# A change to a kernel

A Trainium2 kernel in raw Bass. Each change is traced through the code before it is run; then its result is given, and at the end why.

## The inputs

From the reference program:

~~~python
D_MODEL = 1024
BATCH = 1
SEQ = 256
DEPTH = 2
HEAD_DIM = 64
H_A = 8
KV_RANK = 128
H_IDX = 8
D_IDX = 64
TOPK_MAX = 256
H_B = 8
Q_BLOCK = 128
N_BUCKETS = 32
T5_MAX_DIST = 128
G_C = 8
CHUNK = 128
C_WIDTH = G_C * HEAD_DIM
G_D = 8
D_WIDTH = G_D * HEAD_DIM
CONV_W = 3
D_FF = 2816
N_EVEN = (DEPTH + 1) // 2
N_ODD = DEPTH // 2
ALPHA = (2.0 * DEPTH) ** 0.25
BETA = (8.0 * DEPTH) ** -0.25
LN_EPS = 1e-5
EVEN_WIDTHS = (H_A * HEAD_DIM, KV_RANK, H_IDX * D_IDX, D_IDX, H_IDX,
               H_B * HEAD_DIM, H_B * HEAD_DIM, H_B * HEAD_DIM, H_B)
ODD_WIDTHS = (C_WIDTH, C_WIDTH, D_WIDTH, D_WIDTH, D_WIDTH)
EVEN_PROJ = sum(EVEN_WIDTHS)
ODD_PROJ = sum(ODD_WIDTHS)
EVEN_MIX = H_A * HEAD_DIM + H_B * HEAD_DIM
ODD_MIX = C_WIDTH + D_WIDTH
F32 = jnp.float32
N_MIXERS = 4
GRID_W = 64
MEM_LEN = 256
NORM_EPS = 1e-6
ATT_HEADS = 16
ATT_KV_HEADS = 4
ATT_HEAD_DIM = D_MODEL // ATT_HEADS
ATT_Q_W = ATT_HEADS * ATT_HEAD_DIM
ATT_KV_W = ATT_KV_HEADS * ATT_HEAD_DIM
WINDOW = 128
def setup_inputs(seed=0):
    out = dict(first_inputs(seed))
    for name, value in second_inputs(seed + 1).items():
        if name != "x":
            out[name + "_2"] = value
    return out
def setup_inputs(seed=0):
    import zlib
    import numpy as np
    out = dict(_drawn_inputs(seed))
    spreads = {}
    factors = {'od_sgu_g': 25.086,
     'a_sink_2': 8.0,
     'b_lb_logits_2': 8.0,
     'ffn_conv_b_2': 3.322,
     'od_sgu_b': 2.695}
    for name, (base, spread) in spreads.items():
        noise = np.random.default_rng([zlib.crc32(name.encode()), seed]).standard_normal(out[name].shape)
        drawn = base * np.exp(spread * noise) if base else spread * noise
        out[name] = jnp.asarray(drawn.astype(out[name].dtype))
    for name, factor in factors.items():
        out[name] = (out[name] * factor).astype(out[name].dtype)
    return out
~~~

## The kernel

This version passes the check below. Parts that the changes do not touch are left out, as marked.

~~~python
from contextlib import ExitStack
import numpy as np
import concourse.bass as bass
from concourse import mybir
F32 = mybir.dt.float32
F32R = mybir.dt.float32r
BF16 = mybir.dt.bfloat16
I32 = mybir.dt.int32
ALU = mybir.AluOpType
ACT = mybir.ActivationFunctionType
AX = mybir.AxisListType
ALPHA = 4.0 ** 0.25
# ... lines 13 to 16 left out
NRAW = 3
NSPLIT = 3
ARENA = 14270
def schedule():
    s, first, fills = [], {}, []
    def add(name, n, w=2048, at=0, ends=None, key=None):
        first[key or name] = len(s)
        ends = ends or [1] * n
        s.extend((name, at + i, w, ends[i]) for i in range(n))
    def ffn(k, kind, layer):
        up, down = ("up1", "down1") if kind == 1 else ("up2", "down2")
        first["ffn", k] = len(s)
# ... lines 29 to 53 left out
    add("wa_q", 3, at=1, key="wa_p")
# ... lines 55 to 61 left out
    add("hg_v", 3, at=1, ends=[1, 1, 2], key="hg_w")
    add("hg_t", 16)
    add("hg_o", 2, at=4)
# ... lines 65 to 68 left out
    return s, first, fills
SCHED, FIRST, FILL = schedule()
# ... lines 71 to 96 left out
CC = {}
# ... lines 98 to 103 left out
PC = {}
# ... lines 105 to 112 left out
        self.sem, self.n = sem, 0
# ... lines 114 to 116 left out
class Arena:
    def __init__(self, ar):
        self.ar, self.at = ar, 0
    def __call__(self, n):
        a = self.at
        self.at += n
        assert self.at <= ARENA, self.at
# ... lines 124 to 130 left out
def program(nc, T, out):
    with ExitStack() as ctx:
        pe, ve, ac, po, sp = nc.tensor, nc.vector, nc.scalar, nc.gpsimd, nc.sync
# ... lines 134 to 139 left out
        raw = [sb(f"raw{i}", [128, 2048]) for i in range(NRAW)]
        whi = [sb(f"whi{i}", [128, 2048], F32R) for i in range(NSPLIT)]
        wlo = [sb(f"wlo{i}", [128, 2048], F32R) for i in range(NSPLIT)]
        XS = sb("XS", [128, 8, 512], F32R)
        MS = sb("MS", [128, 12, 512], F32R)
        xn = sb("xn", [128, 2, 1024])
# ... lines 146 to 155 left out
        bank = [ctx.enter_context(nc.psum_tensor(f"ps{i}", [128, 512], F32)) for i in range(8)]
# ... lines 157 to 177 left out
        d_out = sem("d_out")
        w_land = [sem(f"w_land{r}") for r in range(NRAW)]
        d_w0, w_hi0, w_lo0 = sem("d_w0"), sem("w_hi0"), sem("w_lo0")
        w_hi, w_lo_p, w_lo_v, w_done = sem("w_hi"), sem("w_lo_p"), sem("w_lo_v"), sem("w_done")
        dv, aa, pp = mark("dv"), mark("aa"), mark("pp")
# ... lines 183 to 185 left out
        x_tp, x_hi, x_lo = mark("x_tp"), mark("x_hi"), mark("x_lo")
        cb_in = mark("cb_in")
        half = mark("half")
        nv, nr, ly, tp = mark("nv"), mark("nr"), mark("ly"), mark("tp")
        xh, xs0, xs1, xr, sq = mark("xh"), mark("xs0"), mark("xs1"), mark("xr"), mark("sq")
        g_tp, g_cp = mark("g_tp"), mark("g_cp")
        ms_hi, ms_lo = mark("ms_hi"), mark("ms_lo")
        a_sc, a_mx, a_ex, a_nm, a_tn, a_va = (mark("a_" + k) for k in ("sc", "mx", "ex", "nm", "tn", "va"))
        a_pt = [mark("a_pt0"), mark("a_pt1")]
        def load(m):
            name, i, w, _ = SCHED[m]
            o = m - NRAW
            if o >= 0:
                if o not in PLACE:
                    sp.wait_ge(w_done, DONE[o])
                else:
                    if POOLT[o]:
                        sp.wait_ge(w_lo_p, LOP[o])
                    if not POOLT[o] or SHARED[o]:
                        sp.wait_ge(w_lo_v, LOV[o])
            if m == 0:
                sp.dma_start(raw[0][:, 0:1024], T[name][i][:, 0:1024]).then_inc(d_w0, 16)
                sp.dma_start(raw[0][:, 1024:2048], T[name][i][:, 1024:2048]).then_inc(w_land[0], 16)
                return
            sp.dma_start(raw[m % NRAW][:, 0:w], T[name][i]).then_inc(w_land[m % NRAW], 16)
        def landed(engine, m):
            engine.wait_ge(w_land[m % NRAW], 16 * (m // NRAW + 1))
        def parts_of(m):
            return whi[PLACE[m] % NSPLIT], wlo[PLACE[m] % NSPLIT]
        def high_part(m):
            if m in PLACE:
# ... lines 217 to 223 stand in the diff
                landed(ac, m)
                if p >= NSPLIT:
                    ac.wait_ge(w_done, DONE[SPLIT[p - NSPLIT]])
                ac.activation(parts_of(m)[0][:, 0:w], raw[m % NRAW][:, 0:w], ACT.Copy).then_inc(w_hi)
        def low_part_pool(m):
            if m in PLACE and POOLT[m]:
                r, (hi, lo), w = raw[m % NRAW], parts_of(m), SCHED[m][2]
                po.wait_ge(w_hi, PLACE[m] + 1)
                for a in range(0, w // 2 if SHARED[m] else w, 512):
                    c = slice(a, a + 512)
                    ins = po.tensor_tensor(lo[:, c], r[:, c], hi[:, c].bitcast(F32), ALU.subtract)
                ins.then_inc(w_lo_p)
        def low_part_dve(m):
            if m in PLACE and (not POOLT[m] or SHARED[m]):
# ... lines 238 to 244 stand in the diff
                    return
                ve.wait_ge(w_hi, PLACE[m] + 1)
                c = slice(w // 2 if SHARED[m] else 0, w)
                ve.tensor_tensor(lo[:, c], r[:, c], hi[:, c].bitcast(F32), ALU.subtract).then_inc(w_lo_v)
        ahead = {"act": 0, "pool": 0, "dve": 0, "sp": 0}
        def act_weights(m):
            while ahead["act"] <= min(m, NTILE - 1):
                high_part(ahead["act"])
                ahead["act"] += 1
        def pool_weights(m):
            while ahead["pool"] <= min(m, NTILE - 1):
                low_part_pool(ahead["pool"])
                ahead["pool"] += 1
        def dve_weights(m):
            while ahead["dve"] <= min(m, NTILE - 1):
                low_part_dve(ahead["dve"])
                ahead["dve"] += 1
        def sp_weights(m):
            while ahead["sp"] <= min(m, NTILE - 1):
                load(ahead["sp"])
                ahead["sp"] += 1
        def weights(m):
            if POOLT[m]:
                pe.wait_ge(w_lo_p, LOP[m])
            if not POOLT[m] or SHARED[m]:
                pe.wait_ge(w_lo_v, LOV[m])
# ... lines 271 to 285 stand in the diff
                    c = slice(1024 * i + 128 * k, 1024 * i + 128 * k + 128)
                    pe.matmul(d, hi[:, c], S[:, k, 0:256], start=(k == 0), stop=False)
                    pe.matmul(d, hi[:, c], S[:, k, 256:512], start=False, stop=False)
# ... lines 289 to 294 stand in the diff
            times = SCHED[tiles[-1]][3]
            got = [(i,) + parts_of(m) for i, m in enumerate(tiles)]
            seen = -1
            whole = list(range((n + 511) // 512))
            for tt in range(2):
                if times < 4:
                    parts = [(got, whole)]
                elif tt == 0:
                    parts = [(got[:-1], whole), (got[-1:], [0]), (got[-1:], [1])]
                else:
                    parts = [(got, [0]), (got, [1])]
                for some, hs in parts:
                    for i, hi, lo in some:
                        if i > seen:
                            weights(tiles[i])
                            seen = i
                        for j in range(per):
                            k = ks[i * per + j]
                            ready(k, tt)
                            sh = S[:, k, 128 * tt:128 * tt + 128]
                            sl = S[:, k, 256 + 128 * tt:384 + 128 * tt]
                            begin = first and i == 0 and j == 0
                            end = last and i == len(got) - 1 and j == per - 1
                            for p, (x, w) in enumerate(((sh, hi), (sh, lo), (sl, hi))):
                                for h in hs:
                                    ins = pe.matmul(accs[tt][h][:, 0:c], x, w[:, n * j + c * h:n * j + c * h + c],
                                                    start=(begin and p == 0), stop=(end and p == 2))
                    if times == 4 and len(hs) == 1:
                        ins.then_inc(w_done)
                if times == 2 or (times == 1 and tt == 1):
                    ins.then_inc(w_done)
        def output(m0, K, ready):
            n = K // 2
            for i in range(n - 2):
                accumulate([m0 + i], MS, [2 * i, 2 * i + 1], 1024, accs, ready, i == 0, False)
            accumulate([m0 + n - 2, m0 + n - 1], MS, list(range(K - 4, K)), 1024, accs, ready, False, True)
        def ms_ready(base, place=lambda k: k):
            return lambda k, tt: pe.wait_ge(ms_lo.sem, base + place(k) + 1)
        def xs_both(n):
            def ready(k):
                if k % 4 == 0:
                    pe.wait_ge(xs0.sem, 2 * n + k // 4 + 1)
                    pe.wait_ge(xs1.sem, 2 * n + k // 4 + 1)
            return ready
        def xs_half(n):
            return lambda k, tt: pe.wait_ge((xs1 if tt else xs0).sem, 2 * n + (2 if tt else k // 4 + 1))
        def no_wait(k, tt=0):
            return None
        def ms_high(chunk, src):
            ac.activation(MS[:, chunk, 0:256], src, ACT.Copy).then_inc(ms_hi.up())
        def ms_low(chunk, src):
            ve.wait_ge(ms_hi.sem, ms_lo.n + 1)
            ve.tensor_tensor(MS[:, chunk, 256:512], src, MS[:, chunk, 0:256].bitcast(F32),
                             ALU.subtract).then_inc(ms_lo.up())
# ... lines 349 to 356 stand in the diff
        def newton(dst, src, scale, eps, between=lambda: None):
            n = src.shape[1]
            a, b, y = nw[:, 0:n], nw[:, 16:16 + n], dst
            ve.tensor_scalar(a, src, scale, eps, ALU.mult, ALU.add).then_inc(dv.up())
            ve.wait_ge(dv.sem, dv.n)
            ve.tensor_scalar(y.bitcast(I32), a.bitcast(I32), -0.5, 1597463007.0, ALU.mult, ALU.add).then_inc(dv.up())
            ve.wait_ge(dv.sem, dv.n)
            ve.tensor_scalar(a, a, -0.5, None, ALU.mult).then_inc(dv.up())
            for _ in range(3):
                at = dv.n
                between()
                ve.wait_ge(dv.sem, at)
                ve.tensor_tensor(b, y, y, ALU.mult).then_inc(dv.up())
                at = dv.n
                between()
                ve.wait_ge(dv.sem, at)
                ve.tensor_tensor(b, b, a, ALU.mult).then_inc(dv.up())
                at = dv.n
                between()
                ve.wait_ge(dv.sem, at)
                ve.scalar_tensor_tensor(y, b, 1.5, y, ALU.add, ALU.mult).then_inc(dv.up())
            ve.wait_ge(dv.sem, dv.n)
        def acc_done(n, tt, h):
            return DONE[LAST[n]] - 3 + 2 * tt + h
        def xr_at(n, tt, h):
            return 4 * n + 2 * tt + h + 1
        def half_rows(h):
            return slice(512 * h, 512 * h + 512)
        def turn_bank(tt, q):
            return bank[4 + q if tt == 0 else 2 + q]
        def norm_pe(n):
            if n == 0:
                pe.transpose(bank[7][0:32, 0:128], pc[:, PC["rg"][0]:PC["rg"][1]], ident).then_inc(g_tp.up())
            rows = xn if n < 3 else yb
            for tt in range(2):
                for f, i, j in CUTS[n][tt]:
                    fill_pe(n, f, i, j)
                for q in range(2):
                    o = turn_bank(tt, q)
                    if n < 3:
                        pe.wait_ge(xr.sem, xr_at(n, tt, q))
# ... lines 398 to 407 left out
        def fill_pe(n, f, first, end):
            m = FILL[n][f]
            name, i = SCHED[m][0], SCHED[m][1]
            w = raw[m % NRAW]
            if first == 0:
                landed(pe, m)
                if n == 3 and name == "mem_k":
                    pe.wait_ge(xr.sem, xr_at(3, 0, 0))
            for x in range(first, end):
# ... lines 417 to 428 left out
        def fill_act(n):
            for f, m in enumerate(FILL[n]):
                name, i = SCHED[m][0], SCHED[m][1]
                if name == "mem_k":
                    ac.wait_ge(w_done, DONE[m])
                    ac.activation(MK[i // 2][:, 512 * (i % 2):512 * (i % 2) + 512], key_bank(n)[:, :], ACT.Copy).then_inc(f_out.up())
                elif i in (0, 3):
                    ac.wait_ge(w_done, DONE[m])
                    for tt in range(2):
                        ac.activation(MV[i // 2][:, 512 * tt:512 * tt + 512], bank[6 + tt][:, :], ACT.Copy).then_inc(f_out.up())
        def fill_dve(n):
            if n == 3:
                ve.wait_ge(w_done, DONE[FILL[n][0]])
                for tt in range(2):
                    c = slice(512 * tt, 512 * tt + 512)
# ... lines 444 to 449 left out
        def xs_views(tt, q):
            return (XS[:, 4 * q:4 * q + 4, 128 * tt:128 * tt + 128], XS[:, 4 * q:4 * q + 4, 256 + 128 * tt:384 + 128 * tt],
                    turn_bank(tt, q)[:, :].rearrange("p (k t) -> p k t", k=4))
        def xs_act(n, tt):
            for q in range(2):
                hi, lo, bv = xs_views(tt, q)
                ac.wait_ge(tp.sem, 4 * n + 2 * tt + q + 1)
                ac.activation(hi, bv, ACT.Copy).then_inc(xh.up())
        def xs_dve(n, tt):
            for q in range(2):
                hi, lo, bv = xs_views(tt, q)
                ve.wait_ge(xh.sem, 4 * n + 2 * tt + q + 1)
                ve.tensor_tensor(lo, bv, hi.bitcast(F32), ALU.subtract).then_inc((xs1 if tt else xs0).up())
        def layer_norm_dve(n, tt):
            o = 32 * tt
            for h in range(2):
                c = half_rows(h)
# ... lines 467 to 469 left out
                else:
                    ve.wait_ge(xr.sem, xr_at(n - 1, tt, h))
                ve.scalar_tensor_tensor(yb[:, tt, c], xn[:, tt, c], ALPHA, accs[tt][h][:, :], ALU.mult,
# ... lines 473 to 475 left out
            ve.wait_ge(dv.sem, dv.n)
            ve.bn_aggr(st[:, o + 12:o + 14], st[:, o:o + 12]).then_inc(dv.up())
            root_dve(st[:, o + 14:o + 15], st[:, o + 13:o + 14], 1.0, LN_EPS)
            ve.wait_ge(d_gb, 16 * (n + 1))
            for h in range(2):
                c = half_rows(h)
                ve.scalar_tensor_tensor(yb[:, tt, c], yb[:, tt, c], st[:, o + 12:o + 13], gb[:, 0, c], ALU.subtract,
                                        ALU.mult).then_inc(dv.up())
            root_ready()
            for h in range(2):
                c = half_rows(h)
                ve.wait_ge(dv.sem, dv.n - 1 + h)
                ve.scalar_tensor_tensor(xn[:, tt, c], yb[:, tt, c], st[:, o + 14:o + 15], gb[:, 1, c], ALU.mult,
                                        ALU.add).then_inc(xr.up())
        def squares_act(tt, src, at, waits):
            o = 32 * tt + at
            for h in range(2):
                c = 512 * (4 * tt + 2 * (at == 22) + h)
                ac.wait_ge(*waits[h])
                ac.activation(ar[:, c:c + 512], src(h), ACT.Square,
                              accum_out=st[:, o + h:o + h + 1]).then_inc(sq.up())
        got = {"sq": 0}
        def mean_square_dve(tt, at):
            o = 32 * tt + at
            got["sq"] += 2
# ... lines 501 to 507 stand in the diff
            ve.wait_ge(d_gb, 16 * (n + 1))
            ve.wait_ge(sq.sem, got["sq"] + 1)
# ... lines 510 to 526 stand in the diff
                ve.scalar_tensor_tensor(yb[:, tt, c], xn[:, tt, c], st[:, 32 * tt + 19:32 * tt + 20], gp[:, c], ALU.mult,
                                        ALU.mult).then_inc(ly.up())
        def norm_dve(n):
            if n < 3:
                layer_norm_dve(n, 0)
                layer_norm_dve(n, 1)
            elif n == 3:
                layer_norm_dve(n, 0)
                dve_weights(NEXT[n])
                layer_norm_dve(n, 1)
# ... lines 537 to 545 stand in the diff
                return
            xs_dve(n, 0)
            xs_dve(n, 1)
            fill_dve(n)
            dve_weights(NEXT[n] + 1)
        def norm_act(n):
            def of_acc(tt):
                squares_act(tt, lambda h: accs[tt][h][:, :], 22, [(w_done, acc_done(n, tt, h)) for h in range(2)])
            def of_x(tt):
                squares_act(tt, lambda h: xn[:, tt, half_rows(h)], 16, [(xr.sem, xr_at(n, tt, h)) for h in range(2)])
            if n == 0:
                ac.wait_ge(g_tp.sem, 1)
                ac.activation(gp[0:32, 0:128], bank[7][0:32, 0:128], ACT.Copy).then_inc(g_cp.up())
            if n == 3:
                of_x(0)
                of_x(1)
            elif n > 3:
                for tt in range(2):
                    of_acc(tt)
                    if n < 7:
                        of_x(tt)
            if n < 7:
                xs_act(n, 0)
                if n == 5:
                    act_weights(NEXT[n] + 1)
                xs_act(n, 1)
# ... lines 572 to 579 left out
                    root_pool(st[:, 51:52])
            else:
                for o in (0, 32):
                    root_pool(st[:, o + 25:o + 26])
                    if n < 7:
                        root_pool(st[:, o + 19:o + 20])
            if n < 7:
                pool_weights(NEXT[n] + 1)
        def gains_sp(n):
            if n == 0:
                sp.wait_ge(a_sc.sem, 8)
            elif n == 6:
                sp.wait_ge(h_fa.sem, 8)
            else:
                sp.wait_ge(xr.sem, xr_at(n - 1, 1, 1))
            src, rows = (T["c_ln"][n], 2) if n < 4 else (T["c_rg"][n - 4], 1)
            ap = bass.AP(tensor=src.tensor, offset=src.offset, ap=[[0, 128], [1, 1024 * rows]])
            sp.dma_start(gb[:, 0:rows, :].rearrange("p a d -> p (a d)"), ap).then_inc(d_gb, 16)
        def next_gain_sp(n):
            if n == 3:
                sp.wait_ge(g_cp.sem, 1)
                sp.dma_start(pre.rearrange("n (k p) -> (n k) p", p=128), gp[0:32, 0:128]).then_inc(d_pre, 16)
                sp.wait_ge(d_pre, 16)
            else:
                sp.wait_ge(ly.sem, 4 * (n - 3))
            src = pre[n - 3]
            sp.dma_start(gp[:, :], bass.AP(tensor=src.tensor, offset=src.offset, ap=[[0, 128], [1, 1024]])).then_inc(d_gp, 16)
        rb, onehot, mask = ar[:, 5376:8448], ar[:, 8448:8832], ar[:, 11152:11536]
        x_bank = [[6, 7], [4, 5]]
        def bias_rows_pe(heads):
            for h in heads:
                if h >= 4:
                    pe.wait_ge(b_out.sem, h - 3)
                a = PC["relb"][0] + h
                pe.matmul(bank[h % 4][:, 0:384], pc[0:32, a:a + 1].to_broadcast([32, 128]), onehot[0:32, :],
                          start=True, stop=True).then_inc(b_row.up())
        def mem_pe():
            pe.wait_ge(b_out.sem, 8)
            for q in range(4):
                for tt in range(2):
                    pe.wait_ge(m_rw.sem, tt + 1)
                    for i in range(2):
                        k = 2 * q + i
                        last = pe.transpose(bank[q][:, 256 * i + 128 * tt:256 * i + 128 * tt + 128],
                                            gb[:, tt, 128 * k:128 * k + 128], ident)
                last.then_inc(m_tp.up())
        def prelude_pe():
            pe.wait_ge(d_id, 16)
            for tt in range(2):
                pe.wait_ge(d_x[tt], 16)
                for q in range(2):
                    o = bank[x_bank[tt][q]]
                    for i in range(4):
                        k = 4 * q + i
                        last = pe.transpose(o[:, 128 * i:128 * i + 128], xn[:, tt, 128 * k:128 * k + 128], ident)
                    last.then_inc(x_tp.up())
        def x_views(tt, q):
            return (XS[:, 4 * q:4 * q + 4, 128 * tt:128 * tt + 128], XS[:, 4 * q:4 * q + 4, 256 + 128 * tt:384 + 128 * tt],
                    bank[x_bank[tt][q]][:, :].rearrange("p (k t) -> p k t", k=4))
        def prelude_act():
            for tt in range(2):
                for q in range(2):
                    hi, lo, bv = x_views(tt, q)
                    ac.wait_ge(x_tp.sem, 2 * tt + q + 1)
                    ac.activation(hi, bv, ACT.Copy).then_inc(x_hi.up())
            act_weights(1)
        def mem_act():
            ac.wait_ge(d_pc, 16)
            for k in range(8):
                ac.wait_ge(m_tp.sem, k // 2 + 1)
                ac.activation(MEM[:, k, :], bank[k // 2][:, 256 * (k % 2):256 * (k % 2) + 256], ACT.Copy,
                              scale=col("memg", k)).then_inc(m_ev.up())
        def bias_rows_dve(heads):
            for h in heads:
                ve.wait_ge(b_row.sem, h + 1)
                ve.tensor_copy(rb[:, 384 * h:384 * h + 384], bank[h % 4][:, 0:384]).then_inc(b_out.up())
        def prelude_dve():
            ve.memset(mhalf, -0.5).then_inc(half.up())
            for tt in range(2):
                for q in range(2):
                    hi, lo, bv = x_views(tt, q)
                    ve.wait_ge(x_hi.sem, 2 * tt + q + 1)
                    ve.tensor_tensor(lo, bv, hi.bitcast(F32), ALU.subtract).then_inc(x_lo.up())
            dve_weights(1)
            bias_rows_dve(range(8))
            ve.wait_ge(m_sq.sem, 2)
            newton(st[:, 22:24], st[:, 20:22], 1.0 / 1024, RMS_EPS)
            for tt in range(2):
                ve.tensor_scalar(gb[:, tt, :], gb[:, tt, :], st[:, 22 + tt:23 + tt], None, ALU.mult).then_inc(m_rw.up())
            ve.wait_ge(d_cb, 16)
            ve.tensor_copy(cb[:, :], mask).then_inc(cb_in.up())
        def prelude_pool():
            po.wait_ge(half.sem, 1)
        def prelude_sp():
# ... lines 674 to 680 stand in the diff
            for i in range(2):
                sp.dma_start(gb[:, i, :], T["mem_2"][0, 128 * i:128 * i + 128]).then_inc(d_mem[i], 16)
            sp.dma_start(mask, T["c_mask"]).then_inc(d_cb, 16)
            sp.dma_start(cc[:, 128:], T["c_f32"][:, 128:]).then_inc(d_cc, 16)
            sp_weights(4)
            sp.wait_ge(b_out.sem, 8)
            sp.dma_start(skew.rearrange("h (p n) -> p h n", n=384), rb.rearrange("p (h n) -> p h n", h=8)).then_inc(d_skw, 16)
        def top_pe(h, base, s, score):
            if h >= 2:
                pe.wait_ge(a_ex.sem, base + h - 1)
            score(s[h % 2]).then_inc(a_sc.up())
        def turn_pe(h, base, t, P, pairs):
            pe.wait_ge(a_nm.sem, base + h + 1)
            if h >= 2:
                pe.wait_ge(a_pt[h % 2].sem, (base + h) // 2)
            p = P[h % len(P)]
            for a, b in pairs:
                last = pe.transpose(t[h % 2][:, b:b + 128], p[:, a:a + 128], ident)
            last.then_inc(a_tn.up())
        def turned_pe(h, base):
            pe.wait_ge(a_pt[h % 2].sem, (base + h) // 2 + 1)
        def top_dve(h, base, s, NM, segs, sink=None):
            nm = NM[h % 4]
            ve.wait_ge(a_sc.sem, base + h + 1)
            if sink is None and segs[0] == (0, 128):
# ... lines 706 to 710 left out
            if sink is not None:
# ... lines 712 to 715 left out
        def soft_act(h, base, s, P, NM, segs, sink=None):
# ... lines 717 to 722 left out
            if sink is not None:
                ins = ac.activation(nm[:, 6:8], nm[:, 0:2], ACT.Exp, bias=sink[0])
            ins.then_inc(a_ex.up())
        def normal_dve(h, base, P, NM, segs, sink=None):
            nm, p = NM[h % 4], P[h % len(P)]
            ve.wait_ge(a_ex.sem, base + h + 1)
            if sink is not None:
# ... lines 730 to 736 left out
        def copy_act(h, base, t, PT, n):
            if h % 2 == 0:
# ... lines 739 to 741 left out
                ac.activation(PT[0][:, 0:n], t[0][:, 0:n], ACT.Copy).then_inc(a_pt[0].up())
# ... lines 743 to 753 left out
        CT = R(256)
        QI, KI, QX, VB = R(1024), R(256), R(2048), R(1024)
        WK, WV = R(512), R(512)
        QA, CN = QI, KI
        S = R(384)
        RR = [R(384) for _ in range(2)]
        eP = [S] + [R(384) for _ in range(2)] + [RR[0]]
        WI, M8 = R(32), R(16)
        MB = R(192).bitcast(BF16)
        eNM = [R(8) for _ in range(4)]
        QL = [R(256) for _ in range(2)] + [RR[1][:, 0:256]]
        ePT = [R(384) for _ in range(2)]
        KX = gb2
        hx4 = lambda ap, r: ap.rearrange("p (c r t) -> p c r t", r=2, t=256)[:, :, r, :]
        e_ac, e_wi, e_ix, e_re, e_fw = mark("e_ac"), mark("e_wi"), mark("e_ix"), mark("e_re"), mark("e_fw")
        e_fz, e_ab, e_ln, e_cum, e_mb = mark("e_fz"), mark("e_ab"), mark("e_ln"), mark("e_cum"), mark("e_mb")
        e_cn, e_ct, e_qp, e_ql, e_oa, e_po = (mark("e_" + k) for k in ("cn", "ct", "qp", "ql", "oa", "po"))
        esegs = [(0, 128), (128, 384)]
        epairs = [(0, 0), (128, 128), (256, 256)]
        eS, eT, ePAIR = [bank[0], bank[1]], [bank[2], bank[3]], [bank[4], bank[5]]
        ea, ev_, eb, ec, eo = FIRST["ev_a"], FIRST["ev_v"], FIRST["ev_b"], FIRST["ev_c"], FIRST["ev_o"]
        E0 = MS0["even"]
        AT_QB, AT_KB, AT_QA, AT_VB, AT_CT = [6, 8, 10, 12], [7, 9, 11, 15], [16, 17, 17, 18], 14, 5
        def x_ready(k):
            if k == 0:
                pe.wait_ge(x_lo.sem, 3)
# ... lines 780 to 786 stand in the diff
            project(ea + 1, bank[5])
            bias_rows_pe(range(4, 8))
            project(ea + 2, bank[6])
            mem_pe()
            pe.wait_ge(e_ac.sem, 1)
            pe.wait_ge(x_lo.sem, 4)
            for tt in range(2):
                ins = pe.transpose(bank[7][:, 16 * tt:16 * tt + 16], FW[0:16, 128 * tt:128 * tt + 128], ident[0:16, 0:16])
            ins.then_inc(e_fw.up())
            for h in range(0, 8, 2):
                pe.wait_ge(e_ac.sem, 3 + h // 4)
                if h >= 4:
                    pe.wait_ge(e_re.sem, h - 2)
                else:
                    pe.wait_ge(m_ev.sem, 8)
                for tt in range(2):
                    a, b = esegs[tt]
                    c = 256 * (h // 2) + 128 * tt
                    for r in range(2):
                        q = slice(64 * r, 64 * r + 64)
                        ins = pe.matmul(bank[(h + r) % 4][:, a:b], QI[q, c:c + 128], KI[q, 0:b - a], start=True, stop=True)
                        if tt == 1:
                            ins.then_inc(e_ix.up())
            project(ea + 3, bank[4])
            project(ea + 4, bank[5])
            project(ea + 5, bank[6])
            pe.wait_ge(e_wi.sem, 1)
            project(ea + 6, bank[7])
            pe.wait_ge(e_re.sem, 8)
            acc = [[bank[0]], [bank[1]]]
            accumulate([ev_], XS, [0, 1, 2, 3], 512, acc, no_wait, True, False)
            accumulate([ev_ + 1], XS, [4, 5, 6, 7], 512, acc, no_wait, False, True)
            pe.wait_ge(e_ac.sem, 6)
            project(eb, bank[4])
            pe.wait_ge(e_cum.sem, 8)
            pe.wait_ge(cb_in.sem, 1)
            for i in range(-2, 22):
# ... lines 824 to 840 left out
                if i == 0:
                    pe.wait_ge(e_ac.sem, 12)
                    project(eb + 1, bank[7])
                if i == 3:
                    pe.wait_ge(e_ac.sem, 17)
                    project(ec, bank[7])
# ... lines 847 to 875 left out
        def latent_query(h):
            q = slice(64 * (h % 2), 64 * (h % 2) + 64)
# ... lines 878 to 914 left out
        def even_act():
            def out_of(m, i, dst, scale=1.0):
                ac.wait_ge(w_done, DONE[m])
                b = bank[4 + [0, 1, 2, 0, 1, 2, 3, 0, 0, 0, 3, 3][m - ea]]
                ac.activation(dst, b[:, 256 * i:256 * i + 256], ACT.Copy, scale=scale).then_inc(e_ac.up())
            def heads_of(m, i, dst, c, scale=1.0):
                ac.wait_ge(w_done, DONE[m])
                b = bank[4 + [0, 1, 2, 0, 1, 2, 3, 0, 0, 0, 3, 3][m - ea]]
                for r in range(2):
                    p = slice(64 * r, 64 * r + 64)
                    ins = ac.activation(dst[p, 512 * c + 256 * r:512 * c + 256 * r + 256], b[p, 256 * i:256 * i + 256], ACT.Copy,
                                        scale=scale)
                ins.then_inc(e_ac.up())
            act_weights(ea + 2)
            out_of(ea, 0, FW)
            out_of(ea, 1, KI)
# ... lines 931 to 933 left out
            for j in range(2):
                act_weights(ea + 3 + j)
                if j:
                    mem_act()
                ac.wait_ge(w_done, DONE[ea + 1 + j])
                ac.activation(QI[:, 512 * j:512 * j + 512], bank[5 + j][:, :], ACT.Copy, scale=0.125).then_inc(e_ac.up())
# ... lines 940 to 944 left out
            act_weights(ea + 5)
            z = slice(0, 104)
# ... lines 947 to 954 left out
            out_of(ea + 3, 0, CT)
            ac.wait_ge(d_skw, 16)
            heads_of(ea + 3, 1, QX, 0, 0.125)
            for j in range(3):
                act_weights(ea + 6 + j)
                heads_of(ea + 4 + j, 0, KX, j)
                heads_of(ea + 4 + j, 1, QX, j + 1, 0.125)
            act_weights(ev_ + 3)
            for tt in range(2):
                ac.wait_ge(w_done, DONE[ev_ + 1] - 1 + tt)
                ac.activation(VB[:, 512 * tt:512 * tt + 512], bank[tt][:, :], ACT.Copy).then_inc(e_ac.up())
# ... lines 966 to 968 left out
            for i in range(-2, 22):
# ... lines 970 to 981 left out
                if i == 1:
                    ac.wait_ge(w_done, DONE[eb + 1])
                    ac.activation(QA[:, 256:768], bank[7][:, :], ACT.Copy).then_inc(e_ac.up())
# ... lines 985 to 988 left out
                if 0 <= i - 6 < 8:
# ... lines 990 to 993 left out
                    ac.activation(QL[h % 3], bank[7][:, 0:256], ACT.Copy, scale=0.125).then_inc(e_ql.up())
# ... lines 995 to 998 left out
        def even_dve():
# ... lines 1000 to 1030 left out
            z = slice(0, 104)
# ... lines 1032 to 1087 left out
        def even_sp():
            sp_weights(ea + 6)
# ... lines 1090 to 1095 left out
            sp_weights(eo + 1)
# ... lines 1097 to 1105 left out
        def ffn_pe(k):
            n = 2 * k
            ready = ms_ready(MS0[k])
            for m in range(11):
                for j in (2 * m, 2 * m + 1):
# ... lines 1111 to 1114 left out
                    project(ffn_up(k, j), bank[4 + j % 4], xs_both(n) if j == 0 else None)
# ... lines 1116 to 1122 left out
        def ffn_act(k):
            act_weights(ffn_up(k, 1) + 1)
            for j in range(22):
# ... lines 1126 to 1131 left out
                if k < 2:
                    for a in range(2):
                        ins = ac.activation(g[:, 256 * a:256 * a + 256], o[:, 256 * a:256 * a + 256], ACT.Copy, scale=w[a][2])
# ... lines 1135 to 1180 left out
        def ffn_sp(k):
            sp_weights(ffn_up(k, 10) + 4)
# ... lines 1183 to 1185 left out
            sp_weights(NEXT[2 * k + 1])
# ... lines 1187 to 1203 left out
        def odd_pe():
            accumulate([ov], XS, [0, 1, 2, 3], 512, [[bank[0]], [bank[1]]], xs_half(1), True, False)
            accumulate([ov + 1], XS, [4, 5, 6, 7], 512, [[bank[0]], [bank[1]]], xs_half(1), False, True)
            project(ot, bank[4])
            project(ot + 1, bank[5])
            filled(1)
            project(ot + 2, bank[6])
            project(ot + 3, bank[7])
            pe.wait_ge(o_u.sem, 1)
            project(ot + 4, bank[4])
            pe.wait_ge(o_u.sem, 2)
            project(ot + 5, bank[5])
            pe.wait_ge(o_wl.sem, 2)
            pe.wait_ge(d_sb, 16)
            for c in range(4):
# ... lines 1219 to 1222 left out
                w = slice(256 * c, 256 * c + 256)
                for tt in range(2):
                    d = o[:, 256 * tt:256 * tt + 256]
                    x = slice(512 * tt + 128 * c, 512 * tt + 128 * c + 128)
# ... lines 1227 to 1230 left out
            for j in range(2):
                pe.wait_ge(o_x.sem, j + 1)
                project(ot + 6 + j, bank[6 + j])
            output(oo, 8, ms_ready(M0))
        def odd_act():
# ... lines 1236 to 1246 left out
            ac.activation(WH, SW, ACT.Copy).then_inc(o_wh.up())
            for i in range(4):
                act_weights(ot + i + 4)
                if i == 1:
                    ac.wait_ge(o_vn.sem, 1)
                    ac.activation(XH, XC, ACT.Copy).then_inc(o_xh.up())
# ... lines 1253 to 1255 left out
                ac.activation(GC[i % 2], bank[[6, 7, 4, 5][i]][:, 0:256], ACT.Copy).then_inc(o_gc.up())
# ... lines 1257 to 1267 left out
        def odd_dve():
# ... lines 1269 to 1313 left out
            for c in range(4):
                ve.wait_ge(o_mx.sem, c + 1)
                ve.wait_ge(o_u.sem, 2)
                for r in range(2):
                    p = slice(64 * r, 64 * r + 64)
# ... lines 1319 to 1334 left out
        def odd_sp():
# ... lines 1336 to 1338 left out
            sp_weights(ov + 2)
            sp.wait_ge(xr.sem, xr_at(1, 1, 1))
            sp.dma_start(SB, bass.AP(tensor=T["od_sgu_b"].tensor, offset=0, ap=[[0, 1], [1, 1024]])).then_inc(d_sb, 16)
            sp_weights(oo + 1)
# ... lines 1343 to 1360 left out
        def cross_value(X, h, at):
            if h >= 2:
                pe.wait_ge(ms_lo.sem, X.ms1 + h - 1)
            for s in range(2):
                last = pe.matmul(X.vbank[h % 2][:, 0:256], X.MV[:, 512 * s + 128 * h:512 * s + 128 * h + 128],
                                 X.PT[at % 2][:, 256 * s:256 * s + 256], start=(s == 0), stop=(s == 1))
            last.then_inc(a_va.up())
        def cross_query_act(X, j):
            ac.wait_ge(w_done, DONE[X.m0 + j])
            ac.activation(X.XQ[:, 512 * j:512 * j + 512], X.pbank[j][:, :], ACT.Copy,
# ... lines 1371 to 1394 left out
        def window_pe():
            project(wk, bank[4], xs_both(3))
            filled(3)
            project(wq, bank[6])
            rotate_pe(0, bank[7])
            accumulate([wv], XS, list(range(8)), 256, [[bank[0]], [bank[1]]], no_wait, True, True)
            pe.wait_ge(r_out.sem, 1)
            rotate_pe(1, bank[7])
            project(wp, bank[5])
            for i in range(-2, 26):
# ... lines 1405 to 1417 left out
                if i in (0, 1):
                    pe.wait_ge(r_in.sem, 2)
                    project(wp + 1, bank[6], blocks=(i,))
                if i in (5, 6):
                    pe.wait_ge(r_in.sem, 4)
                    project(wp + 2, bank[6], blocks=(i - 5,))
                if i in (8, 9):
                    pe.wait_ge(r_in.sem, 5)
                    project(wx, bank[6], blocks=(i - 8,))
                if i in (11, 12):
                    pe.wait_ge(r_out.sem, 5)
                    project(wx + 1, bank[7], blocks=(i - 11,))
# ... lines 1430 to 1434 left out
        def window_score(o, i):
            c, r, h = whead(i)
            pe.wait_ge(r_qs.sem, 2 + c // 2)
            for tt in range(2):
                t = slice(128 * tt, 128 * tt + 128)
# ... lines 1440 to 1464 left out
        def rope_in_act(i):
# ... lines 1466 to 1468 left out
            ac.activation(wQ[i % 2], bank[[4, 6, 5, 6, 6][i]][:, :], ACT.Copy, scale=0.125 if i else 1.0).then_inc(r_in.up())
# ... lines 1470 to 1479 left out
        def head_rows(r):
            return slice(64 * r, 64 * r + 64)
        def split_act(i):
            ac.wait_ge(r_out.sem, i + 1)
            for r in range(2):
                if i == 0:
                    src = KR[head_rows(r), :].rearrange("p (j t) -> p j t", j=2)
                    ac.activation(KD[head_rows(1 - r), :, r, :], src, ACT.Copy)
                    ins = ac.activation(KD[head_rows(r), :, r, :], src, ACT.Copy)
                else:
                    src = QR[head_rows(r), 512 * i - 512:512 * i].rearrange("p (c t) -> p c t", c=2)
                    ins = ac.activation(QS[head_rows(r), 2 * i - 2:2 * i, r, :], src, ACT.Copy)
# ... lines 1492 to 1507 left out
        def window_act():
# ... lines 1509 to 1515 left out
            for tt in range(2):
                ac.wait_ge(w_done, DONE[wv] - 1 + tt)
                ac.activation(VN[:, 256 * tt:256 * tt + 256], bank[tt][:, 0:256], ACT.Copy).then_inc(r_vn.up())
# ... lines 1519 to 1579 left out
        def window_sp():
            sp_weights(wo + 3)
# ... lines 1582 to 1601 left out
        assert R.at <= 10306
# ... lines 1603 to 1622 left out
        def hgrn_pe():
            accumulate([hv], XS, [0, 1], 1024, accs, xs_half(6 - 1), True, False)
            filled(5)
            project(hx, bank[4], xs_both(6 - 1))
            project(hx + 1, bank[5])
            accumulate([hw], XS, [2, 3], 1024, accs, no_wait, False, False)
            for i in range(2):
                top_pe(i, HB, xS, lambda o, i=i: cross_score(X1, o, i))
            accumulate([hw + 1], XS, [4, 5], 1024, accs, no_wait, False, False)
# ... lines 1632 to 1636 left out
            accumulate([hw + 2], XS, [6, 7], 1024, accs, no_wait, False, True)
# ... lines 1638 to 1640 left out
            for n in range(10):
                if n < 8:
# ... lines 1643 to 1646 left out
                    project(at_z(n), BZ[n % 2])
# ... lines 1648 to 1657 left out
                if n < 8:
# ... lines 1659 to 1662 left out
                    project(at_q(n), BQ[n % 2])
# ... lines 1664 to 1681 left out
        def scores_pe(h):
# ... lines 1683 to 1688 left out
            for tile in range(2):
                for i in range(4):
                    o = 128 * tile + 32 * i
                    r = slice(32 * i, 32 * i + 32)
                    pe.matmul(MAIN[r, 256 * tile + o:256 * tile + o + 32], kf[:, o:o + 32], qf[:, o:o + 32], start=True, stop=True)
                    pe.matmul(DIAG[r, 32 * tile:32 * tile + 32], kb[:, o:o + 32], qb[:, o:o + 32], start=True, stop=True)
            for i in range(4):
                near, far = slice(32 * i, 32 * i + 32), slice(64 * i + 32, 64 * i + 64)
# ... lines 1697 to 1700 left out
            for half_, X in ((64, X2_), (128, X3_)):
                for o in range(0, 256, 2 * half_):
                    L_, R_ = slice(o, o + half_), slice(o + half_, o + 2 * half_)
# ... lines 1704 to 1722 left out
        def hgrn_act():
# ... lines 1724 to 1738 left out
            for tt in range(2):
                for h in range(2):
                    ac.wait_ge(w_done, DONE[hw + 2] - 1 + tt)
                    ac.activation(HV[:, tt, 512 * h:512 * h + 512], accs[tt][h][:, :], ACT.Copy).then_inc(h_vn.up())
# ... lines 1743 to 1885 left out
        def differences_dve(h):
# ... lines 1887 to 1891 left out
            at = dv.n
            ve.tensor_tensor_scan(CS[:, 0:256], M32, lf[:, 0, 1:257], 0.0, ALU.mult, ALU.add)
            ve.tensor_tensor_scan(CS[:, 256:512], lf[:, 1, 0:256], M32, 0.0, ALU.add, ALU.mult).then_inc(dv.up())
            ve.wait_ge(dv.sem, at)
# ... lines 1896 to 1955 left out
        def hgrn_sp():
            sp_weights(LAST[6])
# ... lines 1958 to 2012 left out
        def gpsimd_program():
            prelude_pool()
            even_pool()
            norm_pool(0)
            ffn_pool(0)
            norm_pool(1)
            odd_pool()
            norm_pool(2)
            ffn_pool(1)
            norm_pool(3)
            window_pool()
            norm_pool(4)
            ffn_pool(2)
            norm_pool(5)
            hgrn_pool()
            norm_pool(6)
            ffn_pool(3)
            norm_pool(7)
        def sync_program():
            prelude_sp()
            even_sp()
            ffn_sp(0)
            odd_sp()
            ffn_sp(1)
            window_sp()
# ... lines 2038 to 2047 stand in the diff
        gpsimd_program()
        sync_program()
def constants():
    f = np.float32
    cc = np.zeros((128, NCC), f)
    p, j = np.arange(128)[:, None], np.arange(128)[None, :]
    def put(name, a):
        lo, hi = CC[name]
        cc[:, lo:hi] = a
    put("ident", p == j)
    put("cmf", np.where(j <= p, 0.0, -1e37))
    put("tril", p <= j)
    t = np.arange(256)
    put("m64", (t % 64 != 0)[None])
    put("ones", 1.0)
    m1 = np.ones((128, 2, 256))
    mb = np.zeros((128, 2, 32))
    for tile in range(2):
        for s in range(128):
            b = s // 32
            lo = 128 * tile + 32 * b
            m1[s, tile, lo:lo + 32] = (np.arange(lo, lo + 32) >= 128 * tile + s)
            mb[s, tile] = (np.arange(lo, lo + 32) <= 128 * tile + s)
    put("m1", m1.reshape(128, 512))
    put("mbc", mb.reshape(128, 64))
    inv = f(10000.0) ** (-np.arange(32, dtype=f) / f(32))
# ... lines 2074 to 2091 left out
def layouts(d):
# ... lines 2093 to 2101 left out
    def span(lo, n=1):
        return [np.arange(lo + 128 * i, lo + 128 * i + 128) for i in range(n)]
# ... lines 2104 to 2155 left out
    def put(name, v):
        lo, hi = PC[name]
        par[:v.shape[0], lo:hi] = v
# ... lines 2159 to 2187 left out
~~~

## The check

Each version is built for the chip and then run in the instruction-level simulator with its race detector on. The run must end, and the outputs must be finite and agree with the reference within bounds. A version can fail by a data race, a semaphore race, a deadlock, NaN or inf, wrong values, a read of memory that it has not written, or a refusal by the build. The simulator fills memory that was never written with NaN and refuses most reads of bytes that still belong to an earlier tile.

## Change 1, to the kernel above

~~~diff
--- before.py
+++ after.py
@@ -217,7 +217,8 @@
                 p, w = PLACE[m], SCHED[m][2]
                 if m == 0:
                     ac.wait_ge(d_w0, 16)
-                    ac.activation(whi[0][:, 0:1024], raw[0][:, 0:1024], ACT.Copy).then_inc(w_hi0)
+                    for c in (slice(0, 512), slice(512, 1024)):
+                        ac.activation(whi[0][:, c], raw[0][:, c], ACT.Copy).then_inc(w_hi0)
                     landed(ac, 0)
                     ac.activation(whi[0][:, 1024:2048], raw[0][:, 1024:2048], ACT.Copy).then_inc(w_hi)
                     return
@@ -238,7 +239,7 @@
                 r, (hi, lo), w = raw[m % NRAW], parts_of(m), SCHED[m][2]
                 if m == 0:
                     a, b = slice(0, 1024), slice(1024, 2048)
-                    ve.wait_ge(w_hi0, 1)
+                    ve.wait_ge(w_hi0, 2)
                     ve.tensor_tensor(lo[:, a], r[:, a], hi[:, a].bitcast(F32), ALU.subtract).then_inc(w_lo0)
                     ve.wait_ge(w_hi, 1)
                     ve.tensor_tensor(lo[:, b], r[:, b], hi[:, b].bitcast(F32), ALU.subtract).then_inc(w_lo_v)
@@ -271,15 +272,9 @@
             return parts_of(m)
         def project(m, o, ready=None, blocks=(0, 1)):
             S = XS
-            if m == 0:
-                pe.wait_ge(w_lo0, 1)
-                hi, lo = parts_of(0)
-            else:
-                hi, lo = weights(m)
+            hi, lo = weights(m)
             for i in blocks[:SCHED[m][2] // 1024]:
                 d = o[:, 256 * i:256 * i + 256]
-                if m == 0 and i == 1:
-                    weights(0)
                 for k in range(8):
                     if ready and i == 0:
                         ready(k)
@@ -289,6 +284,21 @@
                     last = pe.matmul(d, lo[:, c], S[:, k, 0:256], start=False, stop=(k == 7))
             if blocks[-1] == 1:
                 last.then_inc(w_done)
+        def project_first(o):
+            hi, lo = parts_of(0)
+            d = o[:, 0:256]
+            for k in range(8):
+                if k % 4 == 0:
+                    pe.wait_ge(x_hi.sem, 3 + k // 4)
+                    pe.wait_ge(w_hi0, 1 + k // 4)
+                pe.matmul(d, hi[:, 128 * k:128 * k + 128], XS[:, k, 0:256], start=(k == 0), stop=False)
+            for k in range(8):
+                x_ready(k)
+                pe.matmul(d, hi[:, 128 * k:128 * k + 128], XS[:, k, 256:512], start=False, stop=False)
+            pe.wait_ge(w_lo0, 1)
+            for k in range(8):
+                pe.matmul(d, lo[:, 128 * k:128 * k + 128], XS[:, k, 0:256], start=False, stop=(k == 7))
+            project(0, o, blocks=(1,))
         def accumulate(tiles, S, ks, n, accs, ready, first, last):
             per = 2048 // n
             c = min(n, 512)
@@ -349,8 +359,8 @@
         def root_dve(dst, src, scale, eps):
             ve.wait_ge(dv.sem, dv.n)
             ve.tensor_scalar(dst, src, scale, eps, ALU.mult, ALU.add).then_inc(nv.up())
-        def root_ready():
-            ve.wait_ge(nr.sem, nv.n)
+        def root_ready(n=None):
+            ve.wait_ge(nr.sem, nv.n if n is None else n)
         def root_pool(dst):
             po.wait_ge(nv.sem, nr.n + 1)
             po.tensor_tensor(dst, dst, mhalf, ALU.pow).then_inc(nr.up())
@@ -501,7 +511,7 @@
             ve.wait_ge(sq.sem, got["sq"])
             ve.tensor_tensor(st[:, o + 2:o + 3], st[:, o:o + 1], st[:, o + 1:o + 2], ALU.add).then_inc(dv.up())
             root_dve(st[:, o + 3:o + 4], st[:, o + 2:o + 3], 1.0 / 1024, RMS_EPS)
-        def residual_dve(n, tt):
+        def residual_dve(n, tt, between=lambda: None):
             def gained(h):
                 c = half_rows(h)
                 ve.tensor_tensor(yb[:, tt, c], accs[tt][h][:, :], gb[:, 0, c], ALU.mult).then_inc(dv.up())
@@ -510,17 +520,20 @@
             gained(0)
             mean_square_dve(tt, 22)
             gained(1)
-            root_ready()
-            ve.wait_ge(dv.sem, dv.n)
+            at, root = dv.n, nv.n
+            between()
+            root_ready(root)
+            ve.wait_ge(dv.sem, at)
             for h in range(2):
                 c = half_rows(h)
                 ve.wait_ge(xr.sem, xr_at(n - 1, tt, h))
                 ve.scalar_tensor_tensor(xn[:, tt, c], yb[:, tt, c], st[:, 32 * tt + 25:32 * tt + 26], xn[:, tt, c],
                                         ALU.mult, ALU.add).then_inc(xr.up())
-        def gained_dve(n, tt):
-            mean_square_dve(tt, 16)
+        def gained_dve(n, tt, root=None):
+            if root is None:
+                mean_square_dve(tt, 16)
             ve.wait_ge(d_gp, 16 * (n - 2))
-            root_ready()
+            root_ready(root)
             for h in range(2):
                 c = half_rows(h)
                 ve.wait_ge(xr.sem, xr_at(n, tt, h))
@@ -537,9 +550,11 @@
                 gained_dve(n, 0)
                 gained_dve(n, 1)
             elif n < 7:
-                for tt in range(2):
-                    residual_dve(n, tt)
-                    gained_dve(n, tt)
+                residual_dve(n, 0)
+                mean_square_dve(0, 16)
+                first = nv.n
+                residual_dve(n, 1, lambda: gained_dve(n, 0, first))
+                gained_dve(n, 1)
             else:
                 residual_dve(n, 0)
                 residual_dve(n, 1)
@@ -674,7 +689,7 @@
             sp.dma_start(cc[:, 0:128], T["c_f32"][:, 0:128]).then_inc(d_id, 16)
             for i in range(2):
                 sp.dma_start(xn[:, i, :], T["x"][0, 128 * i:128 * i + 128]).then_inc(d_x[i], 16)
-            sp_weights(0)
+            sp_weights(1)
             sp.dma_start(pc[:, :], T["c_par"]).then_inc(d_pc, 16)
             sp.dma_start(onehot[0:32, :], T["c_onehot"]).then_inc(d_oh, 16)
             sp_weights(2)
@@ -780,7 +795,7 @@
             if k == 4:
                 pe.wait_ge(x_lo.sem, 4)
         def even_pe():
-            project(ea, bank[4], x_ready)
+            project_first(bank[4])
             pe.wait_ge(d_oh, 16)
             pe.wait_ge(d_pc, 16)
             bias_rows_pe(range(4))
@@ -2038,10 +2053,12 @@
             ffn_sp(2)
             hgrn_sp()
             ffn_sp(3)
-            for tt in range(2):
-                sp.wait_ge(xr.sem, xr_at(7, tt, 1))
-                sp.dma_start(out[0, 128 * tt:128 * tt + 128], xn[:, tt, :]).then_inc(d_out, 16)
-            sp.wait_ge(d_out, 32)
+            sp.wait_ge(xr.sem, xr_at(7, 0, 1))
+            sp.dma_start(out[0, 0:128], xn[:, 0, :]).then_inc(d_out, 16)
+            for h in range(2):
+                sp.wait_ge(xr.sem, xr_at(7, 1, h))
+                sp.dma_start(out[0, 128:256, half_rows(h)], xn[:, 1, half_rows(h)]).then_inc(d_out, 16)
+            sp.wait_ge(d_out, 48)
         tensor_program()
         scalar_program()
         vector_program()
~~~

### Trace

1. The hunks in order:
   - `high_part(0)`: the ACT copy of `raw[0][:, 0:1024]` to `whi[0]` becomes two 512-column copies, each incrementing `w_hi0`.
   - `low_part_dve(0)`: waits `w_hi0` at 2 instead of 1.
   - `project`: loses its `m == 0` branches. The new `project_first(o)` does block 0 of tile 0 in three sweeps (hi·hi, hi·lo of x, lo·hi) on PE, then calls `project(0, o, blocks=(1,))`. It touches XS, `whi[0]`, `wlo[0]`, bank 4, `x_hi`, `x_lo`, `w_hi0`, `w_lo0`.
   - `root_ready` takes an optional count. `residual_dve` takes `between`, and `gained_dve` takes `root`.
   - `norm_dve`, n = 4..6: the second half of tile 0's norm moves inside tile 1's residual. It touches `st`, `yb`, `xn`, `nv`, `nr`, `sq`, `xr`, `ly`.
   - `prelude_sp`: `sp_weights(0)` becomes `sp_weights(1)`.
   - `even_pe`: calls `project_first(bank[4])`.
   - Output: three DMAs on `d_out`, final wait 48.

2. Split hi copy. Are all columns produced before use? Copy 1 writes 0:512 and gives `w_hi0` = 1; copy 2 writes 512:1024 and gives 2. ACT is strict FIFO in the Trainium skill, and both increments are attached to their own copies. DVE reads 0:1024 after 2. PE reads `128 * k` for k = 0..3 (columns 0..511) after `1 + 0`, and k = 4..7 (512..1023) after `1 + 1`. The source half is covered by `ac.wait_ge(d_w0, 16)`. This closes.

3. `project_first`, operand XS. `prelude_act` increments `x_hi` in the order (tt, q) = (0,0), (0,1), (1,0), (1,1), so 1..4. The chunk group k = 0..3 over tokens 0:256 needs (0,0) and (1,0), hence 3; k = 4..7 needs (1,1), hence 4. The code waits `3 + k // 4`, at k = 0 and k = 4. The low sweep calls `x_ready(k)`, which waits `x_lo` 3 at k = 0 and 4 at k = 4. The third sweep waits `w_lo0` 1, which follows DVE's write of `lo[:, 0:1024]`. The operands are ready when read.

4. `project_first`, accumulation. Start is only at k = 0 of sweep one and stop at k = 7 of sweep three, all into `o[:, 0:256]`. Block 1 then uses `o[:, 256:512]` with its own start. That start clears the bank's bits, but block 0 has issued its last matmul and PE matmuls complete in program order, so no partial sum is lost. `blocks[:2]` of `(1,)` is `(1,)`, and `blocks[-1] == 1` gives exactly one `w_done`, as before. `weights(0)` inside `project` covers hi and lo columns 1024:2048, since `w_lo_v` follows `ve.wait_ge(w_hi, 1)`. This part is sound.

5. `project_first`, destination. Who else touches bank 4 at this moment? `x_bank = [[6, 7], [4, 5]]`, so `x_views(1, 0)` is bank 4: PE transposed x into it. It has two readers. ACT reads it in `ac.activation(hi, bv, ACT.Copy).then_inc(x_hi.up())`, the third `x_hi`. DVE reads it in `ve.tensor_tensor(lo, bv, hi.bitcast(F32), ALU.subtract).then_inc(x_lo.up())`, the third `x_lo`, after waiting `x_hi` 3. The new program's first write of bank 4 is the matmul at k = 0, after `pe.wait_ge(x_hi.sem, 3)` and `pe.wait_ge(w_hi0, 1)`. The first of these closes the ACT reader only.

6. Does `w_hi0` carry the DVE read indirectly? ACT order is four x copies, then `act_weights(1)`, whose tile 0 copy waits only `d_w0`. `d_w0` comes from SP's first load, which has no wait on DVE (`o = 0 - NRAW` is negative). In `prelude_act` and the printed branch of `high_part(0)` there is no wait on `x_lo` or any DVE mark. So the chain to PE's first matmul is x_tp → ACT → PE, with no DVE link.

7. What did the old form do? `project(ea, bank[4], x_ready)` called `ready(0)` before the first matmul, and `x_ready(0)` waits `x_lo` 3, which is precisely the completion of DVE's bank 4 read. The new code reaches `x_ready(0)` only in sweep two, after eight matmuls have written `bank[4][:, 0:256]`. In order for the hazard: `x_hi` = 3 releases DVE's subtract on bank 4, while the same increment plus `w_hi0` lets PE overwrite the columns that subtract still reads. The write and the read are unordered. The Trainium skill's PSUM page also states that a TensorE write and a VectorE read of one bank and quadrant at once is a collision, so even the timing-dependent outcome falls in the same class. ACT's fourth x copy and a 512-column weight copy lie between, which gives DVE time, but no semaphore turns that into an order.

8. Bank 5 is not at risk: `project_first` writes bank 4 alone, and later uses of bank 5 follow `x_lo` 4.

9. SP prelude. `load(1)` moves before the `pc` load. `raw[1]` is a fresh slot with `o` negative, so no wait is added, and the later `sp_weights(2)` continues from 2. No cycle arises: nothing in load 1 depends on `d_pc`.

10. Norm reorder at n = 4..6. ACT's order is of_acc(0), of_x(0), of_acc(1), of_x(1), two `sq` each. DVE consumes residual 0 (2), `mean_square_dve(0, 16)` (4), residual 1 (6), and the last mean square in `gained_dve(n, 1)` (8): the same order. Pool powers st 25, 19, 57, 51; DVE's `nv` increments come in that order too. `first` is the count after st 19's argument, and `root` the count after st 57's, so `root_ready(first)` and `root_ready(root)` each name the right power.

11. Within residual 1, `at` is saved before `between()`, which increments only `ly`. The interleaved `gained_dve(n, 0, first)` overwrites `yb[:, 0]` after `xr_at(n, 0, h)`, which marks the last read of that half. Tile 1 uses `yb[:, 1]`. `xr` increments still run (0,0), (0,1), (1,0), (1,1). This closes.

12. Output. `xr_at(7, 0, 1)` = 30, `xr_at(7, 1, 0)` = 31, `xr_at(7, 1, 1)` = 32. Each DMA reads only rows and columns finished at its count. `d_out` totals 48 and is waited only at 48, so partial increments cannot satisfy it.

13. Weighing: the one fault is step 5 to 7, at the very start of the kernel, present in the ordering graph on every schedule since no wait joins DVE's third subtract to PE's first matmul into bank 4. No other place shows a fault. The forecast is that the race detector reports a PE write of bank 4 against the DVE read of it.

Verdict before the run: it fails with a data race (chance of passing: 4 in 100).

### Result

The version failed with a data race.

~~~text
PsumBankConflict: PSUM bank conflict (core 0): PE WRITE(ps4) and the earlier DVE READ(ps4) both use PSUM bank 4, partitions 0-31, and nothing orders them: the earlier instruction is DVE instruction #4 and engine PE is only synchronized with DVE instructions through #0.
Prior Instruction I-12198 : DVE TensorTensor wait:S[s_x_hi]>=3 out=[dt.float32r@XS_set+384:[[4096, 128], [512, 4], [1, 128]]] in=[dt.float32@ps4_set:[[512, 128], [1, 512]], dt.float32@XS_set+128:[[4096, 128], [512, 4], [1, 128]]] op=AluOpType.subtract  update:S[s_x_lo]++1
Current Instruction I-70 :  PE Matmult wait:S[s_w_hi0]>=1 out=[dt.float32@ps4_set:[[512, 128], [1, 256]]] in=[dt.float32r@XS_set:[[4096, 128], [1, 256]], dt.float32r@whi0_set:[[2048, 128], [1, 128]]] start_tensor_calc=True stop_tensor_calc=False tile_size=(128, 128) tile_position=(0, 0) 
~~~

## Trying a fix

Steps 5 to 7 found it. The message's DVE instruction #4 is the subtract waiting `s_x_hi` >= 3 and reading `ps4`; I-70 is the first matmul of `project_first`, whose waits never include `x_lo` 3. The repair puts that wait before sweep one.

~~~diff
--- before.py
+++ after.py
@@ -288,4 +288,5 @@
             hi, lo = parts_of(0)
             d = o[:, 0:256]
+            pe.wait_ge(x_lo.sem, 3)
             for k in range(8):
                 if k % 4 == 0:
~~~

The third `x_lo` increment is attached to the DVE subtract that reads bank 4, so every matmul into the bank now follows it; `x_hi` 3 already covers the ACT reader. DVE's three subtracts wait only for `x_hi`, so no cycle arises, and no count changes. The three sweeps and the split copy stay. The residual risk is a second fault hidden by this early stop, in the norm reorder or the output, but steps 10 to 12 hold. Chance of passing: 92 in 100.

The patched version passed the check.

The run confirms that the added wait ends the reported race and that no second fault shows in the simulator; the patched version was not run on a chip. It cures the fault: `pe.wait_ge(x_lo.sem, 3)` puts DVE's bank 4 read before sweep one. It gives up starting that sweep beside the subtract. `prelude_dve` issues four subtracts that increment `x_lo`; the first three make the awaited count.

## Why change 1 failed

The rule is that accesses by two engines to one PSUM bank on the same 32-partition quadrant must be ordered. Here the write must follow the earlier reads of both ACT and DVE. The message reports the DVE pair, and the Trainium skill's PSUM page gives the rule. Before the change, `ready(0)` ran ahead of the first matmul and supplied that order.

On a chip the skill makes an actual overlap a collision with wrong data. ACT's fourth x copy and a 512-column copy lie between, so whether it overlaps depends on timing (not run).

The trace in hindsight. The forecast was right, by the real cause. Steps 5 to 7 decided it, and they hold. Recounted: `x_hi` order 1 to 4, `xr_at` 30, 31, 32, `d_out` 48, `sq` 2, 4, 6, 8, Pool columns 25, 19, 57, 51.

Step 4 assumes tile 0 takes the `w_lo_v` path; the `POOLT` definition is left out. Step 10's Pool branch and step 11's readers of `yb` rest partly on left-out lines. The patched version keeps the norm, output and prelude load edits and passes with them together, so the simulator found no fault there; no run tested them alone.

To carry over. When a matmul sweep is moved ahead of a wait, check whether that wait also ordered the matmuls after other engines' earlier reads and writes of the destination PSUM bank, on each engine separately, and not only whether the operands are ready.
